# A change to a kernel

A Trainium2 kernel in raw Bass. Each change is traced through the code before it is run; then its result is given, and at the end why.

## The inputs

From the reference program:

~~~python
D_MODEL = 1024
BATCH = 1
SEQ = 128
DEPTH = 1
DEC_BATCH = 1
DEC_SEQ = 1024
PAST_LEN = 256
GRID_W = 64
N_RET_HEADS = 8
RET_DK = 64
RET_DV = 128
D_RET_QK = N_RET_HEADS * RET_DK
D_RET_V = N_RET_HEADS * RET_DV
RET_CHUNK = 128
D_CONV = 1024
CONV_W = 3
N_EXPERTS = 16
EC_CAPACITY_FACTOR = 2
EXPERT_FF = 1024
RMS_EPS = 1e-6
GN_EPS = 1e-5
ROPE_BASE = 10000.0
SPLIT_POINTS = (
    D_RET_QK,
    2 * D_RET_QK,
    2 * D_RET_QK + D_RET_V,
    2 * D_RET_QK + 2 * D_RET_V,
    2 * D_RET_QK + 2 * D_RET_V + D_CONV,
    2 * D_RET_QK + 2 * D_RET_V + 2 * D_CONV,
    2 * D_RET_QK + 2 * D_RET_V + 3 * D_CONV,
    2 * D_RET_QK + 2 * D_RET_V + 3 * D_CONV + D_MODEL,
)
D_IN_TOTAL = 2 * D_RET_QK + 2 * D_RET_V + 3 * D_CONV + 2 * D_MODEL
kernel_name = 'hybrid_retention_shortconv_ecmoe_diffusion_step'
_drawn_inputs = setup_inputs
def setup_inputs(seed: int = 0) -> dict:
    key = jax.random.key(seed)
    ks = jax.random.split(key, 26)
    f32 = jnp.float32
    def nrm(k, shape, scale):
        return jax.random.normal(k, shape, f32) * scale
    base_logit = jnp.asarray(np.log(2.0 ** (5 + np.arange(N_RET_HEADS)) - 1.0), f32)
    st_shape = (DEC_BATCH, DEPTH, N_RET_HEADS, RET_DK, RET_DV)
    return {
        'x_prompt': nrm(ks[0], (BATCH, SEQ, D_MODEL), 1.0),
        'x_sample': nrm(ks[1], (DEC_BATCH, DEC_SEQ, D_MODEL), 1.0),
        'state_ret_fwd': nrm(ks[2], st_shape, 1.0),
        'state_ret_bwd': nrm(ks[3], st_shape, 1.0),
        'c': nrm(ks[4], (DEC_BATCH, D_MODEL), 1.0),
        'c_ctx': nrm(ks[5], (D_MODEL,), 1.0),
        'w_ada': nrm(ks[6], (DEPTH, D_MODEL, 6 * D_MODEL), 0.5 * D_MODEL ** -0.5),
        'b_ada': nrm(ks[7], (DEPTH, 6 * D_MODEL), 0.02),
        'norm_pre_mix': 1.0 + nrm(ks[8], (DEPTH, D_MODEL), 0.05),
        'norm_post_mix': 1.0 + nrm(ks[9], (DEPTH, D_MODEL), 0.05),
        'norm_pre_ffn': 1.0 + nrm(ks[10], (DEPTH, D_MODEL), 0.05),
        'norm_post_ffn': 1.0 + nrm(ks[11], (DEPTH, D_MODEL), 0.05),
        'w_in': nrm(ks[12], (DEPTH, D_MODEL, D_IN_TOTAL), D_MODEL ** -0.5),
        'ret_decay_fwd': base_logit + nrm(ks[13], (DEPTH, N_RET_HEADS), 0.05),
        'ret_decay_bwd': base_logit + nrm(ks[14], (DEPTH, N_RET_HEADS), 0.05),
        'ret_norm_g': 1.0 + nrm(ks[15], (DEPTH, D_RET_V), 0.05),
        'conv_w': nrm(ks[16], (DEPTH, CONV_W, D_CONV), CONV_W ** -0.5),
        'w_ret_o': nrm(ks[17], (DEPTH, D_RET_V, D_MODEL), D_RET_V ** -0.5),
        'w_conv_o': nrm(ks[18], (DEPTH, D_CONV, D_MODEL), D_CONV ** -0.5),
        'w_o': nrm(ks[19], (DEPTH, D_MODEL, D_MODEL), D_MODEL ** -0.5),
        'w_router': nrm(ks[20], (DEPTH, D_MODEL, N_EXPERTS), D_MODEL ** -0.5),
        'w_gate': nrm(ks[21], (DEPTH, N_EXPERTS, D_MODEL, EXPERT_FF), D_MODEL ** -0.5),
        'w_up': nrm(ks[22], (DEPTH, N_EXPERTS, D_MODEL, EXPERT_FF), D_MODEL ** -0.5),
        'w_down': nrm(ks[23], (DEPTH, N_EXPERTS, EXPERT_FF, D_MODEL), EXPERT_FF ** -0.5),
    }
def setup_inputs(seed=0):
    import zlib
    import numpy as np
    out = dict(_drawn_inputs(seed))
    spreads = {}
    factors = {'norm_post_ffn': 4.006, 'ret_norm_g': 3.835}
    for name, (base, spread) in spreads.items():
        noise = np.random.default_rng([zlib.crc32(name.encode()), seed]).standard_normal(out[name].shape)
        drawn = base * np.exp(spread * noise) if base else spread * noise
        out[name] = __import__('jax').numpy.asarray(drawn.astype(out[name].dtype))
    for name, factor in factors.items():
        out[name] = (out[name] * factor).astype(out[name].dtype)
    return out
~~~

## The kernel

This version passes the check below. Parts that the changes do not touch are left out, as marked.

~~~python
from contextlib import ExitStack, contextmanager
import concourse.bass as bass
from concourse import mybir
import numpy as np
ALU = mybir.AluOpType
ACT = mybir.ActivationFunctionType
F32 = mybir.dt.float32
F32R = mybir.dt.float32r
U32 = mybir.dt.uint32
AX_X = mybir.AxisListType.X
P = 128
D = 1024
KD = D // P
CTX, LAT = 128, 1024
TOK = CTX + LAT
NT = TOK // P
HEADS, DK, DV = 8, 64, 128
# ... lines 18 to 21 left out
EXPERTS = 16
CAP_L, CAP_C = 2 * LAT // EXPERTS, 2 * CTX // EXPERTS
CAP = CAP_L + CAP_C
CAP_Q = D // 4
HALF = LAT // 2
HALF_T = HALF // P
E2 = 2 * EXPERTS
# ... lines 29 to 40 left out
R_G1, R_SH2, R_A2, R_G2 = 0, 1, 2, 3
# ... lines 42 to 53 left out
def shape_tables():
    i = np.arange(P)
    f = np.float32
    ident = np.eye(P, dtype=f)
    diff = (i[None, :] - i[:, None]).astype(f)
    fwd, bwd = np.maximum(diff, 0), np.maximum(-diff, 0)
    scale = f(DK ** -0.5)
# ... lines 61 to 84 left out
class Steps:
    def __init__(self, eng, sem):
        self.eng, self.sem, self.base, self.n = eng, sem, 0, 0
    def did(self, ins):
        ins.then_inc(self.sem, 1)
        self.n += 1
    def settle(self):
        self.eng.wait_ge(self.sem, self.base + self.n)
# ... lines 93 to 101 left out
        before = self.n
# ... lines 103 to 108 left out
def build(nc, x_prompt, x_sample, state_f, state_b, c, c_ctx, w_ada, b_ada, n_pre_mix, n_post_mix,
          n_pre_ffn, n_post_ffn, w_in, dec_f, dec_b, gn_g, conv_w, w_ret_o, w_conv_o, w_o, w_router,
          w_gate, w_up, w_down, small_tab, rope_tab, y_prompt, y_sample, new_f, new_b):
    with ExitStack() as ctx:
# ... lines 113 to 115 left out
        def sem(name):
            return ctx.enter_context(nc.semaphore(name))
        def dram(name, shape):
            return nc.dram_tensor(name, shape, F32, kind="Internal").ap()
        FT = TOK * 4
        SL = D * 4
        A_H = 0
        A_W = 2 * KD * FT
# ... lines 124 to 147 left out
        ident = small[:, 0:P]
# ... lines 149 to 152 left out
        AT_EPS = 5 * P + N_POS
        minus_half, gn_eps, rms_eps = (small[:, AT_EPS + a:AT_EPS + b] for a, b in ((0, NT), (NT, 4 + NT), (4 + NT, 4 + 2 * NT)))
# ... lines 155 to 166 left out
        stats = const("stats", [P, 64])
# ... lines 168 to 173 left out
        A_S = off
# ... lines 175 to 198 left out
        merged = at("merged", A_S + FT, [P, TOK])
# ... lines 200 to 206 left out
        Z = A_ZA
        m_raw = [at(f"m_raw{j}", A_S + 3 * FT + j * SL, [P, KD, P]) for j in range(2)]
        wo_raw = [w_raw[:, 0], w_raw[:, 1]] + [at(f"wo_raw{j}", (16 + j) * SL, [P, KD, P])[:] for j in range(2)]
        m_hi = [at(f"m_hi{j}", A_W + j * SL, [P, KD, P], F32R) for j in range(2)]
        m_lo = [at(f"m_lo{j}", A_W + (2 + j) * SL, [P, KD, P], F32R) for j in range(2)]
        x_res = [at(f"x_res{j}", Z + (1 + j) * SL, [P, D]) for j in range(2)]
        norm_bc = at("norm_bc", Z + 3 * SL, [P, 2, D])
        tabs = at("tabs", Z + 8 * SL, [P, 6, D])
        x1 = [at(f"x1_{j}", Z + (14 + j) * SL, [P, D]) for j in range(2)]
        h2 = [at(f"h2_{j}", Z + (16 + j) * SL, [P, D]) for j in range(2)]
# ... lines 217 to 219 left out
        aff = at("aff", A_S + 2 * SL + 512, [P, 1 + HALF_T, 3, EXPERTS])
        flip = at("flip", A_S + SL, [P, 2 * P + 1])
        affT = at("affT", A_S + 3 * SL, [E2 + EXPERTS, HALF + CTX])
# ... lines 223 to 238 left out
        xg_c = at("xg_c", Z + 17 * SL, [CAP_C, D])
# ... lines 240 to 253 left out
        x1_ctx = at("x1_ctx", 0, [P, D])
        g2 = at("g2", SL, [P, 2, D])
        norm_ffn = at("norm_ffn", 3 * SL, [P, D])
        y_all = at("y_all", 4 * SL, [P, NT, D])
# ... lines 258 to 266 stand in the diff
        z_d = dram("z_d", [HEADS, P, TOK])
        x1_d = dram("x1_d", [NT, P, D])
        h2_d = dram("h2_d", [TOK, D])
        ffn_d = dram("ffn_d", [TOK + P // 4, D])
        ffn_q = ffn_d.rearrange("t (a n) -> (t a) n", a=4)
        xp = x_prompt[0]
        xs = x_sample[0].rearrange("(t p) d -> t p d", p=P)
        yp = y_prompt[0]
        ys = y_sample[0].rearrange("(t p) d -> t p d", p=P)
        def cols(w, j):
            return w[:, bass.ds(j * P, P)].rearrange("(k p) n -> p k n", p=P)
# ... lines 278 to 306 left out
        wo_in = [sem(f"wo_in{j}") for j in range(4)]
        m0_hi_most, m0_lo_most = sem("m0_hi_most"), sem("m0_lo_most")
        tabs_in, router_in = [sem("tabs_ctx_in"), sem("tabs_lat_in")], sem("router_in")
        m_in = [sem(f"m_in{j}") for j in range(2)]
# ... lines 311 to 321 stand in the diff
        e_hi_done, e_lo_done, lat_used, raw_used = sem("e_hi_done"), sem("e_lo_done"), sem("lat_used"), sem("raw_used")
        got_l, got_c = sem("got_l"), sem("got_c")
        xg_turned, x_hi_done, x_lo_done, ctx_turned, ctx_copied = (
            sem(n) for n in ("xg_turned", "x_hi_done", "x_lo_done", "ctx_turned", "ctx_copied"))
# ... lines 326 to 333 left out
        m_rstd, x1_rstd, gn_var, gn_rstd = sem("m_rstd"), sem("x1_rstd"), sem("gn_var"), sem("gn_rstd")
# ... lines 335 to 343 left out
        def _(sp):
# ... lines 345 to 353 left out
            sp.dma_start(xa[:, 0, :], xp).then_inc(x_landed, 16)
            sp.dma_start(xa[:, 1:NT, :], xs.rearrange("t p d -> p t d")).then_inc(x_landed, 16)
            for j in range(1, 4):
                load_ada(j)
            def load_w(i, t0, per, c_, src):
                sp.wait_ge(w_lo_done, t0 + per * i + c_ - 1)
                sp.dma_start(w_raw[:, c_ % 2], src).then_inc(w_in_s[c_ % 2], 16)
            w = w_in[0]
            sp.dma_start(rope[:], rope_tab).then_inc(rope_in, 16)
            def load_pair(i):
                for c_ in range(PANEL_UNITS):
# ... lines 365 to 367 left out
                    rows = w[2 * c_ * P:(2 * c_ + 2) * P, :].rearrange("(k p) n -> p k n", p=P)
                    sp.dma_start(dst[:, :, 0:P], rows[:, :, bass.ds(HEAD_Q + P * i, P)]).then_inc(w_in_s[c_ % 2], 16)
                    sp.dma_start(dst[:, :, P:2 * P], rows[:, :, bass.ds(HEAD_K + P * i, P)]).then_inc(w_in_s[c_ % 2], 16)
                    sp.dma_start(dst[:, :, 2 * P:4 * P], rows[:, :, bass.ds(HEAD_V + 2 * P * i, 2 * P)]).then_inc(w_in_s[c_ % 2], 16)
# ... lines 372 to 375 left out
            def load_gates(i):
# ... lines 377 to 384 left out
                for k in range(KD):
# ... lines 386 to 389 left out
                    sp.dma_start(ada_k[k % 2][:], w_ada[0][k * P:(k + 1) * P, bass.ds(2 * D + 512 * i, 512)])\
                      .then_inc(ada_k_in[k % 2], 16)
                sp.dma_start(b_row[:], b_ada[0:1, bass.ds(2 * D + 512 * i, 512)]).then_inc(b_row_in, 16)
# ... lines 393 to 399 left out
            def load_wo(k):
                sp.dma_start(wo_raw[k % 4], w_o[0][k * P:(k + 1) * P, :].rearrange("p (k n) -> p k n", n=P)).then_inc(wo_in[k % 4], 16)
            sp.wait_ge(w_lo_done, T_WO - 1)
# ... lines 403 to 409 stand in the diff
            sp.wait_ge(projected, ended(T_WO - 1))
            load_wo(2)
            load_wo(3)
            for k in range(4, KD):
                sp.wait_ge(wo_lo_done, k - 3)
                load_wo(k)
            sp.wait_ge(projected, ended(T_WO))
            sp.wait_ge(mod_row_stored, 16 * KD)
# ... lines 418 to 438 stand in the diff
                w3 = (w_gate, w_up, w_down)[u // 4]
                if not first:
                    sp.wait_ge(raw_used, 12 * e - 12 + u + 1)
                if not first or u >= 6:
                    sp.wait_ge(raw_in[u % 6], 16 * (2 * e + u // 6))
                sp.dma_start(raw[(u + 8) % 12][:], w3[0][bass.ds(e, 1), (u % 4) * 2 * P:(u % 4 + 1) * 2 * P, :]
                             .rearrange("a (k p) n -> p (a k) n", p=P)).then_inc(raw_in[u % 6], 16)
            sp.wait_ge(wo_lo_done, KD)
            for u in (0, 3):
# ... lines 448 to 462 stand in the diff
            for b in range(2):
                sp.wait_ge(x1_stored[b], 16 * (5 - b))
            sp.wait_ge(raw_used, 12 * (EXPERTS - 1) + 8)
            for j in range(2):
                sp.dma_start(g2[:, j, :], mod_d[j:j + 1, R_G2 * D:(R_G2 + 1) * D].broadcast_to([P, D])).then_inc(g2_in, 16)
            sp.dma_start(norm_ffn[:], n_post_ffn[0:1, :].broadcast_to([P, D])).then_inc(norm_ffn_in, 16)
            sp.dma_start(x1_ctx[:], x1_d[0]).then_inc(x1_landed, 16)
            sp.dma_start(x1_lat[:], x1_d[1:NT].rearrange("t p d -> p t d")).then_inc(x1_landed, 16)
# ... lines 471 to 480 left out
        def _(pool):
            pool.dma_start(lgt[:, 0, 0, :], dec_f[0:1, :].broadcast_to([P, HEADS])).then_inc(dec_in, 16)
            pool.dma_start(lgt[:, 0, 1, :], dec_b[0:1, :].broadcast_to([P, HEADS])).then_inc(dec_in, 16)
            pool.dma_start(lgt[0:DK, 0, 2, :], dec_f[0:1, :].broadcast_to([DK, HEADS])).then_inc(dec_in, 16)
            pool.dma_start(lgt[DK:P, 0, 2, :], dec_b[0:1, :].broadcast_to([DK, HEADS])).then_inc(dec_in, 16)
            pool_steps = Steps(pool, pool_step)
            def rstd(dst, src, eps):
                pool_steps.did(pool.tensor_tensor(dst, src, eps, ALU.add))
                pool_steps.settle()
                power = minus_half[:, 0:dst.shape[-1]] if len(dst.shape) == 2 else \
                    minus_half[:, 0:dst.shape[1] * dst.shape[2]].rearrange("p (t h) -> p t h", h=dst.shape[2])
                return pool.tensor_tensor(dst, dst, power, ALU.pow)
# ... lines 493 to 496 left out
            rstd(x_rstd, x_ms, rms_eps).then_inc(rstd_done, 1)
            def store_pair(i):
# ... lines 499 to 503 left out
                if not isinstance(i, int):
                    pool.wait_ge(gated, N_G * i)
                    plain(pool)
                    pool.dma_start(z_d[bass.ds(2 * i - 2, 2)].rearrange("h p t -> p h t"), zg[:]).then_inc(z_stored, 16)
                for g, tiles in enumerate(GROUPS):
                    pool.wait_ge(gn_var, N_G * i + g + 1)
                    ts = slice(tiles[0], tiles[-1] + 1)
                    rstd(gnr[:, ts, :], gnmv[:, ts, :, 1], gn_eps[:, 0:2 * len(tiles)].rearrange("p (t h) -> p t h", h=2))\
                        .then_inc(gn_rstd, 1)
            store_pair(0)
            with pool_steps.loop(PAIRS, N_G, start=1) as i:
                store_pair(i)
            def store_share(n):
# ... lines 517 to 519 left out
                pool.dma_start(merged_d[bass.ds(n, 1)].rearrange("a p t -> (a p) t"), merged[:]).then_inc(merged_stored, 16)
                pool.wait_ge(mod_row_ready, n + 1)
                plain(pool)
                pool.dma_start(mod_d[:, bass.ds(512 * n, 512)].rearrange("(a w) n -> a w n", a=1), mod_row[:]).then_inc(mod_row_stored, 16)
            each(pool, KD, store_share)
            pool.wait_ge(projected, ended(T_CONVOUT))
            for n in range(KD):
                pool.wait_ge(merged_ready, n)
                pool.wait_ge(conv_z, KD)
                pool.wait_ge(merged_stored, 16 * (KD + n))
# ... lines 530 to 550 stand in the diff
            pool.wait_ge(zero_ready, 2)
            with pool.Fori(0, NT) as t:
                plain(pool)
                pool.dma_start(ffn_d[bass.ds(t * P, P), :], zero[:]).then_inc(ffn_zeroed, 16)
            pool.dma_start(ffn_d[TOK:TOK + P // 4, :], zero[0:P // 4, :]).then_inc(ffn_zeroed, 16)
            pool.wait_ge(ffn_zeroed, 16 * NT + 16)
            for b in range(2):
                pool.wait_ge(x1_stored[b], 16 * (5 - b))
                pool.wait_ge(h2_stored[b], 16 * (5 - b))
            def gather(e):
# ... lines 561 to 563 left out
                pool.indirect_dma_start(xg_l[:], None, h2_d, bass.IndirectOffsetOnAxis(ap=idx_l[:, e:e + 1], axis=0))\
                    .then_inc(got_l, 16)
                pool.indirect_dma_start(xg_c[:], None, h2_d, bass.IndirectOffsetOnAxis(ap=idx_c[:, e:e + 1], axis=0))\
                    .then_inc(got_c, 16)
            pool.wait_ge(sel_read, 5)
            gather(0)
            for e in range(EXPERTS):
# ... lines 571 to 576 left out
                pool.indirect_dma_start(ffn_d, bass.IndirectOffsetOnAxis(ap=idx_l[:, e:e + 1], axis=0), ot_l[:], None,
                                        compute_op=ALU.add).then_inc(added_l, 16)
                pool.indirect_dma_start(ffn_q, bass.IndirectOffsetOnAxis(ap=row_c[:, e:e + 1], axis=0), ot_c[:], None,
                                        compute_op=ALU.add).then_inc(added_c, 16)
            pool.wait_ge(g2_ready, 2)
            for g in range(3):
# ... lines 583 to 586 left out
                rstd(f_rs[:, ts], f_ms[:, ts], rms_eps[:, ts]).then_inc(f_rstd, 1)
            pool.wait_ge(state_stored, 32 * PAIRS)
        @block.tensor
        def _(pe):
# ... lines 591 to 594 left out
            pe.transpose(bank(6, 2 * KD), c_in[:], ident[0:2 * KD, 0:2 * KD]).then_inc(front_turned, 1)
# ... lines 596 to 602 left out
            def turn_x(t):
# ... lines 604 to 606 left out
                for k in range(KD):
                    tr = pe.transpose(ps[:, 4 + 2 * (t % 2) + k // 4, (k % 4) * P:(k % 4 + 1) * P], xa[:, t, k * P:(k + 1) * P], ident)
# ... lines 609 to 616 left out
            for j in range(2 * KD):
                tr = pe.transpose(ps[:, 0, 2 * j:2 * j + 2], mrow[:, j // 4, (j % 4) * P:(j % 4 + 1) * P], ident[0:2, 0:2])
# ... lines 619 to 653 left out
            def turn_tile(i, t):
# ... lines 655 to 657 left out
                for s in range(2):
                    tr = pe.transpose(ps[:, 2, s * P:(s + 1) * P], qk[:, b, s * P:(s + 1) * P], ident)
                if t:
                    for s in range(2):
                        tr = pe.transpose(ps[:, 2, (2 + s) * P:(3 + s) * P], qxs[:, b, s * P:(s + 1) * P], ident)
# ... lines 663 to 708 left out
            def turn_outputs(i, g):
# ... lines 710 to 712 left out
                for s, t in enumerate(GROUPS[g]):
                    for h in range(2):
                        tr = pe.transpose(ps[:, 6 + g % 2, (2 * h + s) * P:(2 * h + s + 1) * P], on[:, t, h * P:(h + 1) * P], ident)
# ... lines 716 to 776 left out
            def mix(n, b, half, first=False):
                if half == 0:
                    if first:
                        pe.wait_ge(m0_lo_most, 1)
                    else:
                        pe.wait_ge(m_lo_done, n + 1)
                        if not isinstance(n, int) or n > 1:
                            pe.wait_ge(x1_ready, n - 1)
# ... lines 785 to 796 left out
            def turn_h2(n, b):
                pe.wait_ge(h2_ready, n + 1)
                pe.wait_ge(h2T_ready, n)
                for k in range(KD):
                    tr = pe.transpose(ps[:, 4 + k // 4, (k % 4) * P:(k % 4 + 1) * P], h2[b][:, k * P:(k + 1) * P], ident)
                tr.then_inc(h2_turned, 1)
            def route(n):
                pe.wait_ge(h2T_ready, n + 1)
                pe.wait_ge(logit_exp, n)
                for k in range(KD):
                    mm = pe.matmul(ps[:, 6, 0:EXPERTS], h2T[:, k, :], w_rt[:, k, :], start=(k == 0), stop=(k == KD - 1))
                mm.then_inc(logit_made, 1)
# ... lines 809 to 815 left out
            def mix_and_route(n, b):
                mix(n, b, 0)
                turn_h2(n - 2, b)
                mix(n, b, 1)
                route(n - 2)
            def two_tiles(i):
                mix_and_route(2 * i + 2, 0)
# ... lines 823 to 835 stand in the diff
            pe.transpose(ps[:, 4, 48:96], sel_f[:, 0:CAP_L], id48)
            pe.transpose(ps[0:CAP_C, 4, 96:112], sel_v[0:EXPERTS, CAP_L:CAP], id16)
            pe.transpose(ps[0:CAP_C, 4, 112:128], sel_f[0:EXPERTS, CAP_L:CAP], id16).then_inc(sel_turned, 1)
            pe.wait_ge(flip_in, 16)
            pe.wait_ge(sel_copied, 1)
            pe.matmul(ps[:, 5, 0:2 * EXPERTS], flip[:, 0:P], halves[:, :, E2:E2 + EXPERTS], start=True, stop=True).then_inc(sel_flipped, 1)
            pe.wait_ge(sel_copied, 2)
            pe.matmul(ps[:, 7, 0:2 * EXPERTS], flip[0:CAP_C, P:2 * P], sel_c[:], start=True, stop=True).then_inc(sel_flipped, 1)
            def turn_rows(e):
                pe.wait_ge(got_l, 16 * (e + 1))
                for half in range(2):
                    for k in range(4 * half, 4 * half + 4):
                        tr = pe.transpose(ps[:, 2 + half, (k % 4) * P:(k % 4 + 1) * P], xg_l[:, k * P:(k + 1) * P], ident)
                    tr.then_inc(xg_turned, 1)
            def turn_context(e):
                for k in range(KD):
                    tr = pe.transpose(ps[:, 4, CAP_Q + k * CAP_C:CAP_Q + (k + 1) * CAP_C], xg_c[:, k * P:(k + 1) * P], id16)
                tr.then_inc(ctx_turned, 1)
            def latent(e, u, bank0, x_h, x_l):
                pe.wait_ge(e_lo_done, 12 * e + u + 1)
                for kk in range(2):
                    k = 2 * (u % 4) + kk
                    first, last = k == 0, k == KD - 1
# ... lines 859 to 877 left out
            def expert(e, last):
# ... lines 879 to 890 left out
                for half in range(2):
                    pe.wait_ge(hid_done, 3 * e + half + 1)
                    for k in range(4 * half, 4 * half + 4):
                        tr = pe.transpose(ps[:, half, (k % 4) * P:(k % 4 + 1) * P], hid[:, k * P:(k + 1) * P], ident)
                    tr.then_inc(hid_turned, 1)
# ... lines 896 to 900 left out
                for m in range(2):
                    tr = pe.transpose(ps[:, 4, m * P:(m + 1) * P], hid_c[:, m * P:(m + 1) * P], ident)
                if not last:
                    turn_context(e + 1)
                else:
                    tr.then_inc(ctx_turned, 1)
                for u in range(8, 12):
                    if u % 2 == 0:
                        pe.wait_ge(hT_hi_done, 2 * e + (u - 8) // 2 + 1)
                        pe.wait_ge(hT_lo_done, 2 * e + (u - 8) // 2 + 1)
                    latent(e, u, 5, hT_hi, hT_lo)
# ... lines 912 to 918 stand in the diff
            turn_context(0)
            expert(0, False)
            with pe.Fori(1, EXPERTS - 1) as e:
# ... lines 922 to 924 left out
        def _(act):
            steps = Steps(act, act_step)
            did, settle = steps.did, steps.settle
# ... lines 928 to 936 left out
            def square_x(t):
                act.wait_ge(ss_done, t)
                plain(act)
                act.activation(sq[:], xa[:, bass.ds(t, 1), :].rearrange("p a n -> p (a n)"), ACT.Square, scale=D ** -0.5,
                               accum_out=x_ms[:, bass.ds(t, 1)]).then_inc(ss_done, 1)
            each(act, NT, square_x)
            act.wait_ge(rstd_done, 1)
            with act.Fori(0, NT) as t:
                at_ = bass.ds(t, 1)
                act.activation(xa[:, at_, :], xa[:, at_, :], ACT.Copy, scale=x_rstd[:, at_]).then_inc(x_norm, 1)
# ... lines 947 to 953 left out
            act.activation(gchunk[:], lg[:, 2, :], ACT.Exp, scale=pos[:, 2:3]).then_inc(front_act, 1)
            def split(t0, per, i, c_):
# ... lines 956 to 960 left out
                act.copy(w_hi[:, c_ % 2], w_raw[:, c_ % 2]).then_inc(w_hi_done, 1)
# ... lines 962 to 967 left out
            def split_gate(i, c_):
# ... lines 969 to 971 left out
                act.copy(w_hi[:, c_], w_raw[:, c_]).then_inc(w_hi_done, 1)
# ... lines 973 to 1023 left out
            def pair(i, last=False):
                first = isinstance(i, int) and i == 0
# ... lines 1026 to 1052 left out
            for k in range(KD):
# ... lines 1054 to 1057 left out
                act.copy(z_hi[:, k, :], z_ret[:, k, :] if k < KD - 2 else zg[:, k - KD + 2, :]).then_inc(z_hi_done, 1)
# ... lines 1059 to 1065 left out
            def conv_tiles(i):
                for s in range(2):
# ... lines 1068 to 1078 left out
                    act.copy(z_hi[:, bass.ds(j, 1), :].rearrange("p a t -> p (a t)"), ccT[:]).then_inc(z_hi_done, 1)
# ... lines 1080 to 1090 left out
            def high_wo(k):
                act.wait_ge(wo_in[k % 4], 16 * (k // 4 + 1))
                act.copy(wo_hi[:, k, :], wo_raw[k % 4].rearrange("p k n -> p (k n)")).then_inc(wo_hi_done, 1)
            def high_of_first(b):
                act.wait_ge(m_in[b], 16)
                ins = act.copy(m_hi[b][:, 0:KD - 1, :], m_raw[b][:, 0:KD - 1, :])
                if b == 0:
# ... lines 1098 to 1104 stand in the diff
            for k in range(1, 6):
                high_wo(k)
            high_of_last(0)
            high_wo(6)
# ... lines 1109 to 1112 left out
            def high_m(n, b, landed):
                act.wait_ge(m_in[b], landed)
                act.wait_ge(m_made, n - 1)
                act.copy(m_hi[b][:], m_raw[b][:]).then_inc(m_hi_done, 1)
            def square_m(n, b):
                act.wait_ge(m_made, n + 1)
                act.wait_ge(x1_sq, n)
                act.activation(sq2[:].rearrange("p (a n) -> p a n", a=2), ps[:, 2 * b:2 * b + 2, :], ACT.Square, scale=D ** -0.5,
                               accum_out=stats[:, 4 + b:5 + b]).then_inc(m_sq, 1)
            def square_x1(n, b):
                act.wait_ge(x1_ready, n + 1)
                act.wait_ge(m_sq, n + 1)
                act.activation(sq2[:], x1[b][:], ACT.Square, scale=D ** -0.5, accum_out=stats[:, 6 + b:7 + b]).then_inc(x1_sq, 1)
            def h2_features(n):
                act.wait_ge(h2_turned, n + 1)
                if not isinstance(n, int) or n:
                    act.wait_ge(logit_made, n)
                act.copy(h2T[:].rearrange("p (a k) n -> p a (k n)", a=2), ps[:, 4:6, :]).then_inc(h2T_ready, 1)
            def exp_logits(n):
                act.wait_ge(logit_max, n + 1)
                plain(act)
                act.activation(aff_of(n), ps[:, 6, 0:EXPERTS], ACT.Exp,
                               bias=stats[:, 10:11], accum_out=stats[:, 11:12]).then_inc(logit_exp, 1)
            def mix_step(n, b, landed=None, square=True):
                if square:
                    square_m(n - 1, 1 - b)
                if not isinstance(n, int) or n >= 3:
                    exp_logits(n - 3)
                if landed is not None:
                    high_m(n + 1, 1 - b, landed)
                if square:
                    square_x1(n - 1, 1 - b)
                if not isinstance(n, int) or 2 <= n <= 10:
                    h2_features(n - 2)
            act.wait_ge(m_lo_done, 2)
            act.wait_ge(merged_stored, 16 * 2 * KD)
            mix_step(1, 1, 32)
            mix_step(2, 0, 32)
            with act.Fori(0, 2) as i:
                mix_step(2 * i + 3, 1, 16 * (i + 3))
# ... lines 1153 to 1161 stand in the diff
                    act.wait_ge(lat_used, 12 * e + u - 3)
                act.copy(e_hi[u % 4][:].rearrange("p k n -> p (k n)"), raw[(u + 8) % 12][:].rearrange("p k n -> p (k n)"))\
                   .then_inc(e_hi_done, 1)
            def high_rows(e):
                for half in range(2):
                    act.wait_ge(xg_turned, 2 * e + half + 1)
                    act.copy(x_hi[:, 4 * half:4 * half + 4, :].rearrange("p k n -> p (k n)"), ps[:, 2 + half, :]).then_inc(x_hi_done, 1)
            def copy_context(e, turned, rows, hidden):
                act.wait_ge(ctx_turned, turned)
                if rows:
                    ins = act.copy(xc[:, :, 0:CAP_C], ps[:, 4, CAP_Q:CAP_Q + KD * CAP_C].rearrange("p (k n) -> p k n", n=CAP_C))
                if rows and hidden:
                    did(ins)
                if hidden:
                    ins = act.copy(hcT[:].rearrange("p m n -> p (m n)"), ps[:, 4, 0:CAP_Q])
                ins.then_inc(ctx_copied, 1)
            def expert(e, last):
# ... lines 1179 to 1189 left out
                for half in range(2):
                    act.wait_ge(hid_turned, 2 * e + half + 1)
                    act.copy(hT_hi[:, 4 * half:4 * half + 4, :].rearrange("p k n -> p (k n)"), ps[:, half, :]).then_inc(hT_hi_done, 1)
# ... lines 1193 to 1197 left out
            act.wait_ge(x1_ready, NT)
# ... lines 1199 to 1206 left out
            for t in range(NT):
# ... lines 1208 to 1210 left out
                act.activation(sq3[:], f_all[:, t, :], ACT.Square, scale=D ** -0.5, accum_out=f_ms[:, t:t + 1]).then_inc(f_sq, 1)
        @block.vector
        def _(dve):
            steps = Steps(dve, dve_step)
            did, settle = steps.did, steps.settle
# ... lines 1216 to 1304 left out
            def rotate(i, t):
# ... lines 1306 to 1310 left out
                src = kvb[:, b, :]
# ... lines 1312 to 1327 left out
                def both_ways(dst, at_, weights):
                    x = qk[:, b, at_:at_ + P].rearrange("p (h c) -> p h c", h=2).unsqueeze(2).broadcast_to([P, 2, 2, DK])
                    w_ = weights[:, bass.ds(2 * i, 2), :].unsqueeze(3).broadcast_to([P, 2, 2, DK])
# ... lines 1331 to 1407 left out
            def pair(i, last=False):
                first = isinstance(i, int) and i == 0
# ... lines 1410 to 1495 left out
            with steps.loop(KD // 2, 12) as i:
                for s in range(2):
# ... lines 1498 to 1516 left out
                    dve.tensor_tensor(ccT[:, CTX:TOK], cbT[:, CTX:TOK], u[:, CTX + 1:TOK + 1], ALU.mult).then_inc(conv_z_raw, 1)
# ... lines 1518 to 1522 left out
            def merge(n):
# ... lines 1524 to 1526 left out
                dve.tensor_tensor(banks(merged), ps[:, 3:6, 0:CB], banks(gate), ALU.mult).then_inc(dve_evicted, 1)
                dve.wait_ge(dve_evicted, ED_CONVOUT + n + 1)
                dve.wait_ge(ret_part_in, 16 * (n + 1))
                dve.tensor_tensor(merged[:], merged[:], ret_part[:], ALU.add).then_inc(merged_ready, 1)
# ... lines 1531 to 1539 left out
            def low_of_first(b):
                dve.wait_ge(m0_hi_most, 1) if b == 0 else dve.wait_ge(m_hi_done, 2)
                ks = slice(0, KD - 1)
                ins = dve.tensor_tensor(m_lo[b][:, ks, :], m_raw[b][:, ks, :], m_hi[b][:, ks, :].bitcast(F32), ALU.subtract)
                if b == 0:
                    ins.then_inc(m0_lo_most, 1)
# ... lines 1546 to 1552 stand in the diff
            for k in range(1, 6):
                low_wo(k)
            merge(KD - 1)
            low_of_last(0)
# ... lines 1557 to 1560 left out
            def low_m(n, b):
                dve.wait_ge(m_hi_done, n + 1)
                dve.tensor_tensor(m_lo[b][:], m_raw[b][:], m_hi[b][:].bitcast(F32), ALU.subtract).then_inc(m_lo_done, 1)
            def residual(n, b, w_, landed):
                dve.wait_ge(m_rstd, n + 1)
                if not (isinstance(n, int) and n < 2):
                    dve.wait_ge(x1_stored[b], landed - 16)
                    dve.wait_ge(x1_sq, n - 1)
                did(dve.scalar_tensor_tensor(x1[b][:].rearrange("p (a n) -> p a n", a=2), ps[:, 2 * b:2 * b + 2, :],
                                             stats[:, 8 + b:9 + b], tabs[:, R_G1 * 2 + w_, :].rearrange("p (a n) -> p a n", a=2),
                                             ALU.mult, ALU.mult))
                dve.wait_ge(xr_in[b], landed)
                settle()
                dve.tensor_tensor(x1[b][:], x1[b][:], x_res[b][:], ALU.add).then_inc(x1_ready, 1)
            def ffn_input(n, b, w_, landed):
                dve.wait_ge(x1_rstd, n + 1)
                if not (isinstance(n, int) and n < 2):
                    dve.wait_ge(h2_stored[b], landed - 16)
                    dve.wait_ge(h2_turned, n - 1)
                did(dve.scalar_tensor_tensor(h2[b][:], x1[b][:], stats[:, 12 + b:13 + b], tabs[:, R_A2 * 2 + w_, :], ALU.mult, ALU.mult))
                settle()
                dve.tensor_tensor(h2[b][:], h2[b][:], tabs[:, R_SH2 * 2 + w_, :], ALU.add).then_inc(h2_ready, 1)
            def top_logit(n):
                dve.wait_ge(logit_made, n + 1)
                did(dve.tensor_reduce(stats[:, 20:21], ps[:, 6, 0:EXPERTS], AX_X, ALU.max))
                settle()
                dve.tensor_scalar(stats[:, 10:11], stats[:, 20:21], -1.0, None, ALU.mult).then_inc(logit_max, 1)
            def affinities(n):
                a = aff_of(n)
                dve.wait_ge(logit_exp, n + 1)
                did(dve.reciprocal(stats[:, 21:22], stats[:, 11:12]))
# ... lines 1592 to 1598 stand in the diff
                settle()
            def mix_step(n, b, w_, landed=None, more=True, mixed=True):
                routed = not isinstance(n, int) or n >= 3
                if routed:
                    top_logit(n - 3)
                if mixed:
                    residual(n - 1, 1 - b, w_, landed)
                if more:
                    low_m(n + 1, 1 - b)
                if routed:
                    affinities(n - 3)
                if mixed:
                    ffn_input(n - 1, 1 - b, w_, landed)
# ... lines 1612 to 1640 stand in the diff
                    settle()
# ... lines 1642 to 1647 stand in the diff
            for b in range(2):
                dve.wait_ge(x1_stored[b], 16 * (5 - b))
            for q in range(2):
                low(0, q)
            dve.wait_ge(sel_turned, 1)
            dve.tensor_copy(halves[:], ps[:, 4, 0:96].rearrange("p (a e) -> p a e", a=2)).then_inc(sel_copied, 1)
            dve.tensor_copy(sel_c[:], ps[0:CAP_C, 4, 96:128]).then_inc(sel_copied, 1)
            dve.tensor_copy(idx_c[:], ps[0:CAP_C, 4, 112:128]).then_inc(sel_read, 1)
            a_v, a_i, spare, d = halves[:, 0, 0:EXPERTS], halves[:, 1, 0:EXPERTS], halves[:, 0, EXPERTS:E2], halves[:, 1, EXPERTS:E2]
# ... lines 1657 to 1659 left out
            dve.tensor_tensor(val_l[:], a_v, b_v, ALU.max).then_inc(sel_read, 1)
            did(dve.tensor_tensor(spare, a_v, b_v, ALU.is_ge))
            did(dve.scalar_tensor_tensor(d, a_i, -float(HALF), b_i, ALU.add, ALU.subtract))
            settle()
            did(dve.tensor_tensor(d, d, spare, ALU.mult))
            settle()
            dve.scalar_tensor_tensor(idx_l[:], b_i, float(HALF), d, ALU.add, ALU.add).then_inc(sel_read, 1)
            dve.wait_ge(sel_flipped, 2)
            dve.tensor_copy(val_c[:], ps[:, 7, 0:EXPERTS]).then_inc(sel_read, 1)
            dve.tensor_scalar(row_c[:], ps[:, 7, EXPERTS:2 * EXPERTS], 4.0, flip[:, 2 * P:2 * P + 1], ALU.mult, ALU.add)\
               .then_inc(sel_read, 1)
            dve.wait_ge(sel_read, 5)
# ... lines 1672 to 1677 left out
            def expert(e, last):
# ... lines 1679 to 1699 left out
                else:
                    dve.wait_ge(g2_in, 32)
                    dve.wait_ge(norm_ffn_in, 16)
                    for w_ in range(2):
                        dve.tensor_tensor(g2[:, w_, :], g2[:, w_, :], norm_ffn[:], ALU.mult).then_inc(g2_ready, 1)
# ... lines 1705 to 1755 left out
~~~

## The check

Each version is built for the chip and then run in the instruction-level simulator with its race detector on. The run must end, and the outputs must be finite and agree with the reference within bounds. A version can fail by a data race, a semaphore race, a deadlock, NaN or inf, wrong values, a read of memory that it has not written, or a refusal by the build. The simulator fills memory that was never written with NaN and refuses most reads of bytes that still belong to an earlier tile. The race detector takes semaphore waits and drains, with what follows from them, as order. Queue order serves between TensorE's matmuls and transposes, except in the row-tile case below; on another engine it does not order a compute instruction's write after an earlier compute instruction's read, whatever the distance. It also counts as data races, when nothing orders them, two engines on one PSUM bank and 32-partition quadrant, reads included; two matmuls from different row tiles of one tiling mode into one bank and quadrant; and two Pool instructions in which different Q7 cores both read or both write the same 16 partitions, the cores being counted from each operand's start partition. A wait on an engine's compute instruction covers its earlier compute instructions. Most reads of SBUF or PSUM bytes last written under another tensor's name are refused, padding included.

## Change 1, to the kernel above

~~~diff
--- before.py
+++ after.py
@@ -258,9 +258,11 @@
         f_all = at("f_all", Z, [P, NT, D])
         sq3 = at("sq3", Z + 16 * SL, [P, D])
         def aff_of(n):
-            if isinstance(n, int) and n > HALF_T:
-                return aff[:, n - HALF_T, 2, :]
-            return aff[:, bass.ds(n, 1), 0:1, :].rearrange("p a b e -> p (a b e)")
+            if isinstance(n, int) and n == NT - 1:
+                return aff[:, 0, 0, :]
+            if isinstance(n, int) and n >= HALF_T:
+                return aff[:, n + 1 - HALF_T, 2, :]
+            return aff[:, bass.ds(n + 1, 1), 0:1, :].rearrange("p a b e -> p (a b e)")
         ps = ctx.enter_context(nc.psum_tensor("ps", [P, 8, 512], F32))
         mod_d = dram("mod_d", [2, 4 * D])
         merged_d = dram("merged_d", [KD, P, TOK])
@@ -311,11 +313,12 @@
         xr_in = [sem(f"xr_in{j}") for j in range(2)]
         m_hi_done, m_lo_done, m_made, m_sq = sem("m_hi_done"), sem("m_lo_done"), sem("m_made"), sem("m_sq")
         x1_ready, x1_sq, h2_ready = sem("x1_ready"), sem("x1_sq"), sem("h2_ready")
+        ctx_scaled = sem("ctx_scaled")
         x1_stored, h2_stored = ([sem(f"{n}{j}") for j in range(2)] for n in ("x1_stored", "h2_stored"))
         h2_turned, h2T_ready, logit_made, logit_max, logit_exp, aff_done = (
             sem(n) for n in ("h2_turned", "h2T_ready", "logit_made", "logit_max", "logit_exp", "aff_done"))
-        aff_turned, affT_ready, sel_ready, sel_turned, sel_read = (
-            sem(n) for n in ("aff_turned", "affT_ready", "sel_ready", "sel_turned", "sel_read"))
+        aff_turned, tabs_ready, sel_ready, sel_turned, sel_read = (
+            sem(n) for n in ("aff_turned", "tabs_ready", "sel_ready", "sel_turned", "sel_read"))
         flip_in, sel_copied, sel_flipped = sem("flip_in"), sem("sel_copied"), sem("sel_flipped")
         zero_ready, ffn_zeroed = sem("zero_ready"), sem("ffn_zeroed")
         raw_in = [sem(f"raw_in{j}") for j in range(6)]
@@ -403,7 +406,7 @@
             load_wo(0)
             sp.wait_ge(merged_stored, 16 * (2 * KD - 1))
             for b in range(2):
-                sp.dma_start(m_raw[b][:, 0:KD - 1, :], merged_d[0:KD - 1, :, b * P:(b + 1) * P].rearrange("k p n -> p k n"))\
+                sp.dma_start(m_raw[b][:, 0:KD - 1, :], merged_d[0:KD - 1, :, (b + 1) * P:(b + 2) * P].rearrange("k p n -> p k n"))\
                   .then_inc(m_in[b], 16)
             sp.wait_ge(w_lo_done, T_WO)
             load_wo(1)
@@ -418,21 +421,19 @@
             def load_tab(j, w_):
                 sp.dma_start(tabs[:, 2 * j + w_, :], mod_d[w_:w_ + 1, j * D:(j + 1) * D].broadcast_to([P, D])).then_inc(tabs_in[w_], 16)
             def load_norm(j, v):
-                sp.dma_start(norm_bc[:, j, :], v[0:1, :].broadcast_to([P, D])).then_inc(tabs_in[0], 16)
-            sp.dma_start(x_res[0][:], xp).then_inc(xr_in[0], 16)
-            load_tab(R_G1, 0)
+                sp.dma_start(norm_bc[:, j, :], v[0:1, :].broadcast_to([P, D])).then_inc(tabs_in[1], 16)
+            sp.dma_start(x_res[0][:], xs[0]).then_inc(xr_in[0], 16)
+            load_tab(R_G1, 1)
             load_norm(0, n_post_mix)
-            load_tab(R_A2, 0)
+            load_tab(R_A2, 1)
             load_norm(1, n_pre_ffn)
-            load_tab(R_SH2, 0)
-            sp.dma_start(x_res[1][:], xs[0]).then_inc(xr_in[1], 16)
-            for j in (R_G1, R_A2, R_SH2):
-                load_tab(j, 1)
+            load_tab(R_SH2, 1)
+            sp.dma_start(x_res[1][:], xs[1]).then_inc(xr_in[1], 16)
             sp.wait_ge(merged_stored, 16 * 2 * KD)
             sp.dma_start(w_rt[:], w_router[0].rearrange("(k p) e -> p k e", p=P)).then_inc(router_in, 16)
-            def load_m(t, b, src):
+            def load_m(t, b, tile, src):
                 sp.wait_ge(m_lo_done, t - 1)
-                sp.dma_start(m_raw[b][:], merged_d[:, :, bass.ds(t * P, P)].rearrange("k p n -> p k n")).then_inc(m_in[b], 16)
+                sp.dma_start(m_raw[b][:], merged_d[:, :, bass.ds(tile * P, P)].rearrange("k p n -> p k n")).then_inc(m_in[b], 16)
                 sp.wait_ge(x1_ready, t - 1)
                 sp.dma_start(x_res[b][:], src).then_inc(xr_in[b], 16)
             def load_unit(e, u, first):
@@ -448,15 +449,17 @@
                 load_unit(0, u, True)
             with sp.Fori(0, 3) as i:
                 for b in range(2):
-                    load_m(2 * i + b + 2, b, xs[bass.ds(2 * i + b + 1, 1)].rearrange("a p d -> (a p) d"))
-            load_m(8, 0, xs[7])
+                    load_m(2 * i + b + 2, b, 2 * i + b + 3, xs[bass.ds(2 * i + b + 2, 1)].rearrange("a p d -> (a p) d"))
+            load_m(8, 0, 0, xp)
+            for j in (R_G1, R_A2, R_SH2):
+                load_tab(j, 0)
             sp.wait_ge(m_made, NT)
             load_unit(0, 1, True)
             load_unit(0, 2, True)
+            for u in range(4, 12):
+                load_unit(0, u, True)
             sp.wait_ge(x1_sq, NT)
             sp.dma_start(flip[:], small_tab[:, N_SMALL:N_SMALL + 2 * P + 1]).then_inc(flip_in, 16)
-            for u in range(4, 12):
-                load_unit(0, u, True)
             with sp.Fori(1, EXPERTS) as e:
                 for u in range(12):
                     load_unit(e, u, False)
@@ -530,21 +533,40 @@
                 pool.dma_start(ret_part[:], merged_d[n]).then_inc(ret_part_in, 16)
                 pool.wait_ge(merged_ready, n + 1)
                 pool.dma_start(merged_d[n], merged[:]).then_inc(merged_stored, 16)
-            def store(t, b):
-                pool.wait_ge(m_sq, t + 1)
+            def m_deviation(n, b):
+                pool.wait_ge(m_sq, n + 1)
                 rstd(stats[:, 8 + b:9 + b], stats[:, 4 + b:5 + b], rms_eps[:, 0:1]).then_inc(m_rstd, 1)
-                pool.wait_ge(x1_ready, t + 1)
+            def x1_deviation(n, b):
+                pool.wait_ge(x1_sq, n + 1)
+                rstd(stats[:, 12 + b:13 + b], stats[:, 6 + b:7 + b], rms_eps[:, 0:1]).then_inc(x1_rstd, 1)
+            def store_x1(n, b, tile):
+                pool.wait_ge(x1_ready, n + 1)
                 plain(pool)
-                pool.dma_start(x1_d[bass.ds(t, 1)].rearrange("a p d -> (a p) d"), x1[b][:]).then_inc(x1_stored[b], 16)
-                pool.wait_ge(x1_sq, t + 1)
-                rstd(stats[:, 12 + b:13 + b], stats[:, 6 + b:7 + b], rms_eps[:, 0:1]).then_inc(x1_rstd, 1)
-                pool.wait_ge(h2_ready, t + 1)
+                pool.dma_start(x1_d[bass.ds(tile, 1)].rearrange("a p d -> (a p) d"), x1[b][:]).then_inc(x1_stored[b], 16)
+            def store_h2(n, b, tile):
+                pool.wait_ge(h2_ready, n + 1)
                 plain(pool)
-                pool.dma_start(h2_d[bass.ds(t * P, P), :], h2[b][:]).then_inc(h2_stored[b], 16)
+                pool.dma_start(h2_d[bass.ds(tile * P, P), :], h2[b][:]).then_inc(h2_stored[b], 16)
             with pool_steps.loop(4, 4) as i:
-                store(2 * i, 0)
-                store(2 * i + 1, 1)
-            store(8, 0)
+                for b in range(2):
+                    m_deviation(2 * i + b, b)
+                    store_x1(2 * i + b, b, 2 * i + b + 1)
+                    x1_deviation(2 * i + b, b)
+                    store_h2(2 * i + b, b, 2 * i + b + 1)
+            m_deviation(8, 0)
+            pool.wait_ge(tabs_ready, 1)
+            pool.wait_ge(ctx_scaled, 1)
+            pool_steps.did(pool.tensor_tensor(x1[0][:], x1[0][:], tabs[:, R_G1 * 2, :], ALU.mult))
+            pool.wait_ge(xr_in[0], 16 * 5)
+            pool_steps.settle()
+            pool.tensor_tensor(x1[0][:], x1[0][:], x_res[0][:], ALU.add).then_inc(x1_ready, 1)
+            store_x1(8, 0, 0)
+            x1_deviation(8, 0)
+            pool.wait_ge(ctx_scaled, 2)
+            pool_steps.did(pool.tensor_tensor(h2[0][:], h2[0][:], tabs[:, R_A2 * 2, :], ALU.mult))
+            pool_steps.settle()
+            pool.tensor_tensor(h2[0][:], h2[0][:], tabs[:, R_SH2 * 2, :], ALU.add).then_inc(h2_ready, 1)
+            store_h2(8, 0, 0)
             pool.wait_ge(logit_made, NT)
             pool.memset(zero[:], 0.0).then_inc(zero_ready, 1)
             pool.memset(xc[:], 0.0).then_inc(zero_ready, 1)
@@ -823,13 +845,16 @@
                 mix_and_route(2 * i + 3, 1)
             each(pe, 3, two_tiles)
             mix_and_route(8, 0)
-            for n in (7, 8):
-                turn_h2(n, n % 2)
-                route(n)
+            turn_h2(7, 1)
+            route(7)
+            pe.wait_ge(aff_done, NT - 1)
+            for t in range(HALF_T):
+                tr = pe.transpose(ps[0:E2 + EXPERTS, 2, t * P:(t + 1) * P], aff[:, 1 + t, :, :].rearrange("p a e -> p (a e)"), ident)
+            tr.then_inc(aff_turned, 1)
+            turn_h2(8, 0)
+            route(8)
             pe.wait_ge(aff_done, NT)
-            for t in range(HALF_T):
-                pe.transpose(ps[0:E2 + EXPERTS, 0, t * P:(t + 1) * P], aff[:, 1 + t, :, :].rearrange("p a e -> p (a e)"), ident)
-            pe.transpose(ps[0:EXPERTS, 1, 0:P], aff[:, 0, 0, :], ident).then_inc(aff_turned, 1)
+            pe.transpose(ps[0:EXPERTS, 3, 0:P], aff[:, 0, 0, :], ident).then_inc(aff_turned, 1)
             pe.wait_ge(sel_ready, 2)
             id16, id48 = ident[0:EXPERTS, 0:EXPERTS], ident[0:E2 + EXPERTS, 0:E2 + EXPERTS]
             pe.transpose(ps[:, 4, 0:48], sel_v[:, 0:CAP_L], id48)
@@ -912,7 +937,6 @@
                     if u == 8:
                         pe.wait_ge(ctx_copied, e + 2)
                     context(u, 7, 0, hidden_c)
-            pe.wait_ge(affT_ready, 1)
             pe.wait_ge(sel_read, 5)
             pe.wait_ge(got_c, 16)
             turn_rows(0)
@@ -1098,7 +1122,7 @@
                     ins.then_inc(m0_hi_most, 1)
             def high_of_last(b):
                 act.wait_ge(merged_ready, KD)
-                act.copy(m_hi[b][:, KD - 1, :], merged[:, b * P:(b + 1) * P]).then_inc(m_hi_done, 1)
+                act.copy(m_hi[b][:, KD - 1, :], merged[:, (b + 1) * P:(b + 2) * P]).then_inc(m_hi_done, 1)
             act.wait_ge(projected, ended(T_WO - 1))
             high_wo(0)
             high_of_first(0)
@@ -1153,9 +1177,19 @@
                 mix_step(2 * i + 4, 0, 16 * (i + 3))
             mix_step(7, 1, 16 * 5)
             mix_step(8, 0)
-            mix_step(9, 1)
-            mix_step(10, 0, square=False)
-            mix_step(11, 1, square=False)
+            square_m(8, 0)
+            exp_logits(6)
+            h2_features(7)
+            exp_logits(7)
+            act.wait_ge(m_rstd, NT)
+            act.wait_ge(x1_stored[0], 16 * 4)
+            act.activation(x1[0][:].rearrange("p (a n) -> p a n", a=2), ps[:, 0:2, :], ACT.Copy, scale=stats[:, 8:9]).then_inc(ctx_scaled, 1)
+            square_x1(8, 0)
+            act.wait_ge(x1_rstd, NT)
+            act.wait_ge(h2_stored[0], 16 * 4)
+            act.activation(h2[0][:], x1[0][:], ACT.Copy, scale=stats[:, 12:13]).then_inc(ctx_scaled, 1)
+            h2_features(8)
+            exp_logits(8)
             def high(e, u):
                 act.wait_ge(raw_in[u % 6], 16 * (2 * e + u // 6 + 1))
                 if not isinstance(e, int) or 12 * e + u >= 4:
@@ -1546,7 +1580,7 @@
             def low_of_last(b):
                 dve.wait_ge(m_hi_done, b + 1)
                 dve.wait_ge(merged_ready, KD)
-                dve.tensor_tensor(m_lo[b][:, KD - 1, :], merged[:, b * P:(b + 1) * P], m_hi[b][:, KD - 1, :].bitcast(F32),
+                dve.tensor_tensor(m_lo[b][:, KD - 1, :], merged[:, (b + 1) * P:(b + 2) * P], m_hi[b][:, KD - 1, :].bitcast(F32),
                                   ALU.subtract).then_inc(m_lo_done, 1)
             low_wo(0)
             low_of_first(0)
@@ -1592,7 +1626,7 @@
                 settle()
                 dve.tensor_scalar(a, a, stats[:, 21:22], None, ALU.mult).then_inc(aff_done, 1)
             def tables(w_):
-                dve.wait_ge(tabs_in[w_], 16 * (3 if w_ else 5))
+                dve.wait_ge(tabs_in[w_], 16 * (5 if w_ else 3))
                 g1_, a2_ = tabs[:, R_G1 * 2 + w_, :], tabs[:, R_A2 * 2 + w_, :]
                 did(dve.tensor_tensor(g1_, g1_, norm_bc[:, 0, :], ALU.mult))
                 did(dve.scalar_tensor_tensor(a2_, a2_, 1.0, norm_bc[:, 1, :], ALU.add, ALU.mult))
@@ -1612,29 +1646,26 @@
             dve.wait_ge(merged_stored, 16 * 2 * KD)
             dve.wait_ge(m_lo_done, 2)
             did(dve.memset(aff[:, :, 1, :], 0.0))
-            tables(0)
-            mix_step(1, 1, 0, 16)
             tables(1)
+            mix_step(1, 1, 1, 16)
             mix_step(2, 0, 1, 16)
             with steps.loop(2, 8) as i:
                 mix_step(2 * i + 3, 1, 1, 16 * (i + 2))
                 mix_step(2 * i + 4, 0, 1, 16 * (i + 2))
             mix_step(7, 1, 1, 16 * 4)
             mix_step(8, 0, 1, 16 * 4, more=False)
-            mix_step(9, 1, 1, 16 * 5, more=False)
-            mix_step(10, 0, 1, more=False, mixed=False)
-            mix_step(11, 1, 1, more=False, mixed=False)
+            top_logit(6)
+            affinities(6)
+            tables(0)
+            dve.tensor_copy(stats[:, 30:31], stats[:, 31:32]).then_inc(tabs_ready, 1)
+            top_logit(7)
+            affinities(7)
             def low(e, u):
                 dve.wait_ge(e_hi_done, 12 * e + u + 1)
                 dve.tensor_tensor(e_lo[u % 4][:].rearrange("p k n -> p (k n)"), raw[(u + 8) % 12][:].rearrange("p k n -> p (k n)"),
                                   e_hi[u % 4][:].rearrange("p k n -> p (k n)").bitcast(F32), ALU.subtract).then_inc(e_lo_done, 1)
-            dve.wait_ge(aff_turned, 1)
-            did(dve.tensor_copy(affT[0:EXPERTS, HALF:HALF + CTX], ps[0:EXPERTS, 1, 0:P]))
-            dve.tensor_copy(affT[:, 0:HALF], ps[0:E2 + EXPERTS, 0, :]).then_inc(affT_ready, 1)
-            dve.wait_ge(affT_ready, 1)
-            for rows, pool_of, first, rounds in ((slice(0, EXPERTS), affT[0:EXPERTS, HALF:HALF + CTX], CAP_L, CAP_C // 8),
-                                                 (slice(0, E2 + EXPERTS), affT[:, 0:HALF], 0, CAP_L // 8)):
-                for r in range(rounds):
+            def select(rows, pool_of, first, rounds):
+                for r in rounds:
                     here = slice(first + 8 * r, first + 8 * r + 8)
                     settle()
                     did(dve.max(sel_v[rows, here], pool_of))
@@ -1642,6 +1673,17 @@
                     did(dve.max_index(sel_i[rows, here], sel_v[rows, here], pool_of))
                     settle()
                     did(dve.match_replace(pool_of, sel_v[rows, here], pool_of, -1.0))
+            latents = slice(0, E2 + EXPERTS), affT[:, 0:HALF], 0
+            dve.wait_ge(aff_turned, 1)
+            did(dve.tensor_copy(affT[:, 0:HALF], ps[0:E2 + EXPERTS, 2, :]))
+            select(*latents, range(10))
+            top_logit(8)
+            affinities(8)
+            select(*latents, range(10, 12))
+            dve.wait_ge(aff_turned, 2)
+            did(dve.tensor_copy(affT[0:EXPERTS, HALF:HALF + CTX], ps[0:EXPERTS, 3, 0:P]))
+            select(slice(0, EXPERTS), affT[0:EXPERTS, HALF:HALF + CTX], CAP_L, range(CAP_C // 8))
+            select(*latents, range(12, CAP_L // 8))
             settle()
             dve.tensor_scalar(sel_f[:, 0:CAP_L], sel_i[:, 0:CAP_L], float(CTX), None, ALU.add).then_inc(sel_ready, 1)
             dve.tensor_copy(sel_f[0:EXPERTS, CAP_L:CAP], sel_i[0:EXPERTS, CAP_L:CAP]).then_inc(sel_ready, 1)
~~~

### Trace

**Step 1, hunks in order.**
- `aff_of`: slot map now n to n+1, context last.
- Semaphores: `ctx_scaled` new; `affT_ready` replaced by `tabs_ready`.
- SP: first `m_raw` loads take column tiles 1 and 2; table loads reordered; `load_m` gains `tile`; `load_unit(0, 4..11)` moves ahead of the `x1_sq` wait.
- Pool: stores split into four functions; Pool finishes tile n=8 in `x1[0]`, `h2[0]`.
- PE: latent affinity transposes into bank 2, context into bank 3; `affT_ready` wait removed.
- ACT: unrolled tail, scaling copies of PSUM banks 0 and 1.
- DVE: `tables(0)` late, dummy `stats[:, 30:31]` copy, split `select`.

**Step 2, tile numbering.** n=0..7 are the latents, n=8 the context. First loads use columns `(b + 1) * P`, and `high_of_last` and `low_of_last` slice `merged` alike. In the loop, i=0, b=0 gives t=2, tile 3, `xs[2]`; i=2, b=1 gives t=7, tile 8, `xs[7]`. Then `load_m(8, 0, 0, xp)`. Stores use `2 * i + b + 1`, so `h2_d` row is 128 + latent index, matching `float(CTX)`. Consistent.

**Step 3, `aff` slots.** The DVE and ACT loops call n-3 = 0, 1 then 2, 3 symbolically, giving slots 1..4 of band 0. Integer calls 4..7 give slots 1..4 of band 2. n=8 gives `aff[:, 0, 0, :]`. Band 1 is zeroed by the memset. Every byte the four transposes read is written.

**Step 4, residual counts.** `residual(0)` waits `xr_in[0]` at 16, `residual(1)` waits `xr_in[1]` at 16, the loop reaches 32 and 48, and `residual(7)` waits 64. The context waits `16 * 5` on `xr_in[0]`: loads t=0,2,4,6,8 make five. `load_m(8)` overwrites `x_res[0]` after `x1_ready` 7, which is `residual(6)`. `tabs_in[1]` gets three tabs and two norms, 80; `tabs_in[0]` gets three, 48. Both waits match.

**Step 5, can it deadlock?** DVE: `top_logit(6)`, `affinities(6)`, `tables(0)`, `tabs_ready`, then n=7. `tables(0)` needs SP past `load_m(8)`, whose waits are `m_lo_done` 7 and `x1_ready` 7. ACT's `exp_logits(7)` needs `top_logit(7)`, which needs `route(7)`, which needs `h2_features(7)`, earlier on ACT, and `exp_logits(6)`. ACT then waits `m_rstd` 9, which needs Pool past `store_h2(7)` and `m_sq` 9, both earlier. PE waits `aff_done` 8, met by `affinities(7)`. Pool's context work needs `tabs_ready`, `ctx_scaled`, `xr_in` and, in `x1_deviation(8, 0)`, `x1_sq` 9 from ACT's `square_x1(8)`, besides `m_sq` 9. DVE's `top_logit(8)`, after ten select rounds, needs `route(8)`, whose `logit_exp` 8 is already produced. `aff_turned` 2 follows `affinities(8)`. There is no cycle.

**Step 6, ACT writing `x1[0]` and `h2[0]`.** Earlier users of `x1[0]` (n=6): the store DMA, covered by `x1_stored[0], 16 * 4` (n=0,2,4,6); DVE's `ffn_input(6)`, covered by `h2_features(6)` through `h2_turned` 7 and `h2_ready` 7; ACT's own `square_x1(6)`, covered through `m_rstd` 9, which rests on `m_sq` 9. For `h2[0]`: `h2_stored[0], 16 * 4` and `h2_turned` 7. Pool then modifies in place after `ctx_scaled`, with `settle()` between its two ops. `square_x1(8)` waits `x1_ready` 9. All are ordered.

**Step 7, two engines incrementing `x1_ready` and `h2_ready`.** Can Pool's ninth arrive before DVE's eighth? Pool's loop has already waited 8 on each in `store_x1(7)` and `store_h2(7)`. So each value has one meaning.

**Step 8, PSUM.** ACT reads banks 0 and 1 after `m_made` 9, while PE writes 2, 4, 5 and 6. The PSUM page of the Trainium skill says collisions are by bank and quadrant, so distinct banks are safe. Bank 2's prior readers were `square_m(7)` and `residual(7)`; `aff_done` 8 comes after `residual(7)`, which itself follows `m_rstd` 8. DVE's bank 2 and bank 3 copies wait `aff_turned` 1 and 2. Does removing the `affT_ready` wait expose `turn_rows(0)`, which writes both banks? PE still has `pe.wait_ge(sel_read, 5)`, and those DVE increments follow both copies. PE's later writes to banks 0 and 1 follow `h2_ready` 9, which rests on `ctx_scaled`. Closed.

**Step 9, select.** Rounds 0-9, 10-11 and 12-15 make 16 = `CAP_L // 8`; the context has two. Each round settles before its first instruction, covering the `affT` copies and the previous `match_replace`. `affinities(8)` rewrites `stats[:, 21:22]` after many settles. `affinities(7)` follows `top_logit(7)`'s settle, which covers the n=6 read on the same engine. `affT` (A_S+12288 to 14848) overlaps `m_raw[0]` (from 13824); its last reader `low_m(8)` precedes `mix(8)` on PE, on which `aff_turned` rests. Where `sel_v` and `sq2` lie is left out.

**Step 10, early raw loads.** Units 4..11 fill `raw[0..7]`, now after `m_made` 9 only. The addresses are left out. The printed waits fit 2·SL each from 0: `raw[8]` on `wo_raw[2..3]` at 16-18 SL, after `wo_lo_done`; `raw[9..10]` on `m_hi`/`m_lo` at 18-22 SL, after `m_made`. Under that layout `raw[0..7]` lies below 16 SL, away from the Z buffers. `flip` keeps its `x1_sq` wait. The raw semaphores count as before.

**Step 11, Pool's tables and operands.** All of Pool's new operands are SBUF, which it may access. `tabs_ready` follows both table products on DVE, and DVE's `tabs_in[0]` wait covers the SH2 row. The ACT copies use a per-partition scale, the form already used on `xa`. Pool loop trips have four `did` calls, matching `loop(4, 4)`.

**Step 12, the dummy copy.** `dve.tensor_copy(stats[:, 30:31], stats[:, 31:32])`: who writes column 31? Printed uses of `stats` touch 4 to 13, 20 and 21. The tensor has 64 columns, and vector code that could write it (lines 1216 to 1304 among others) is left out. If column 31 is unwritten, this is a refused read. The printed lines neither show a writer nor establish its absence, so it remains open.

**Step 13, weighing.** No order, count or index fault follows from the printed code. The open risk is column 31, which would fail as an unwritten read. The riskiest shown new access is ACT's write of `x1[0]` over tile 6, closed by `act.wait_ge(x1_stored[0], 16 * 4)` with `m_rstd` and `h2_turned`. The forecast is a pass, with reserve for the dummy read.

Verdict before the run: it passes the check (chance of passing: 69 in 100).

### Result

The version read memory that it had not written, or went out of bounds.

~~~text
RuntimeError: Attempt to read data for sbuf tensor stats_72 (id: 29) accessed memory that's uninitialized
~~~

## Trying a fix

Step 12 found it: `stats_72` is `stats`, and the refused read is column 31 in the copy that carries `tabs_ready`; the run shows it unwritten. The increment needs a DVE instruction with no unwritten input, after `tables(0)`; a memset of column 30 supplies that without touching the shared `tables`.

~~~diff
--- before.py
+++ after.py
@@ -1658,5 +1658,5 @@
             affinities(6)
             tables(0)
-            dve.tensor_copy(stats[:, 30:31], stats[:, 31:32]).then_inc(tabs_ready, 1)
+            dve.memset(stats[:, 30:31], 0.0).then_inc(tabs_ready, 1)
             top_logit(7)
             affinities(7)
~~~

The memset reads nothing, stands where the copy stood and gives the same single increment, after both table products on the same engine, so Pool's wait keeps its meaning and no `did` count changes. It writes the column the copy wrote, which no printed line uses. What remains is that the refused read hid a later fault, most likely in the placement of `sel_v` beside `sq2` or in the early raw loads, whose addresses are left out. A pass is likelier. Chance of passing: 79 in 100.

The patched version passed the check.

The run confirms that the read of column 31 was the fault, and no second one showed; it was not run on a chip. The message names no column; that the one-line patch passes settles it. The patch cures the fault: the new instruction has no source, and `tabs_ready` still follows both products of `tables(0)`. It gives up no overlap and no part of the change, and adds no order.

## Why change 1 failed

The deciding rule stands in the check: a version can fail by a read of memory that it has not written, and such a read by a `tensor_copy` on DVE fails whether or not its result is used. Before the change no printed line needed this carrier: DVE itself read the rows of `tabs` that `tables` made, and no printed Pool line read them, so there was no `tabs_ready` to raise.

On a chip the copy would move whatever column 31 holds into column 30. No printed line uses column 30, so by the code nothing depends on the value and only the checker objects; not run on a chip.

The trace in hindsight. Step 12 quoted the right line, asked who writes column 31, found no printed writer, and left the question open because vector code is left out. Step 13 then forecast a pass with that read unresolved, on the assumption that an unseen line might fill the column. The printed code leaned the other way: every other printed use of `stats` stays within columns 4 to 13, 20 and 21, the change adds no write to column 31, and no printed line reads the copy's result. Such a carrier for an increment gives no reason to expect an earlier writer. Step 13 also ranked ACT's write of `x1[0]` as the riskiest new access shown, although step 6 had closed that one and step 12 had left column 31 open.

To carry over. When a change adds a dummy instruction only to carry a semaphore increment, check its source operand for a write before it as for any other read; if no printed line writes those bytes and nothing printed points to a writer in the lines left out, hold the unwritten read to be the likelier outcome.
